# A change to a kernel

A Trainium2 kernel in raw Bass. Each change is traced through the code before it is run; then its result is given, and at the end why.

## The inputs

From the reference program:

~~~python
D_MODEL = 1024
BATCH = 1
SEQ = 1024
DEPTH = 2
N_A = DEPTH // 2
N_B = DEPTH - N_A
RET_HEADS = 4
RET_QK_DIM = D_MODEL // RET_HEADS
RET_V_DIM = 2 * D_MODEL // RET_HEADS
RET_CHUNK = 128
ROPE_BASE = 10000.0
RET_IN_WIDTH = 2 * RET_HEADS * RET_QK_DIM + 2 * RET_HEADS * RET_V_DIM
FOX_HEADS = 16
FOX_HEAD_DIM = D_MODEL // FOX_HEADS
Q_BLOCK = 128
FORGET_BIAS_CENTER = 2.0
D_FF = 4 * D_MODEL
EPS = 1e-6
MAX_POS_OFFSET = 4096
kernel_name = "yoco_retention_forgetting_attention_adaln"
_drawn_inputs = setup_inputs
def setup_inputs(seed: int = 0) -> dict:
    key = jax.random.key(seed)
    ks = jax.random.split(key, 24)
    f32 = jnp.float32
    D = D_MODEL
    def w(k, shape, fan_in, s=1.0):
        return jax.random.normal(k, shape, f32) * (s * fan_in ** -0.5)
    def gain(k, shape):
        return 1.0 + 0.02 * jax.random.normal(k, shape, f32)
    x = jax.random.normal(ks[0], (BATCH, SEQ, D), f32)
    c = jax.random.normal(ks[1], (BATCH, D), f32)
    offset = jax.random.randint(ks[2], (BATCH, 1), 0, MAX_POS_OFFSET, dtype=jnp.int32)
    positions = offset + jnp.arange(SEQ, dtype=jnp.int32)[None, :]
    return {
        "x": x,
        "c": c,
        "positions": positions,
        "norm_mix_gain": gain(ks[3], (DEPTH, D)),
        "norm_mlp_gain": gain(ks[4], (DEPTH, D)),
        "w_ada": w(ks[5], (DEPTH, D, 6 * D), D, 0.5),
        "b_ada": 0.02 * jax.random.normal(ks[6], (DEPTH, 6 * D), f32),
        "w_mlp_in": w(ks[7], (DEPTH, D, D_FF), D),
        "w_mlp_out": w(ks[8], (DEPTH, D_FF, D), D_FF),
        "ret_w_in": w(ks[9], (N_A, D, RET_IN_WIDTH), D),
        "ret_norm_gain": gain(ks[10], (N_A, RET_HEADS, RET_V_DIM)),
        "ret_w_out": w(ks[11], (N_A, RET_HEADS * RET_V_DIM, D), RET_HEADS * RET_V_DIM),
        "kv_norm_gain": gain(ks[12], (D,)),
        "kv_w_ada": w(ks[13], (D, 2 * D), D, 0.5),
        "kv_b_ada": 0.02 * jax.random.normal(ks[14], (2 * D,), f32),
        "kv_w": w(ks[15], (D, 2 * D + FOX_HEADS), D),
        "forget_bias": FORGET_BIAS_CENTER + 0.1 * jax.random.normal(ks[16], (FOX_HEADS,), f32),
        "k_norm_gain": gain(ks[17], (FOX_HEAD_DIM,)),
        "fox_w_in": w(ks[18], (N_B, D, 2 * D), D),
        "q_norm_gain": gain(ks[19], (N_B, FOX_HEAD_DIM)),
        "fox_w_out": w(ks[20], (N_B, D, D), D),
    }
def setup_inputs(seed=0):
    import zlib
    import numpy as np
    out = dict(_drawn_inputs(seed))
    spreads = {}
    factors = {'norm_mix_gain': 7.494,
     'norm_mlp_gain': 4.746,
     'ret_norm_gain': 8.0,
     'kv_norm_gain': 31.413,
     'kv_b_ada': 8.0,
     'forget_bias': 8.0,
     'k_norm_gain': 32.922,
     'q_norm_gain': 32.906}
    for name, (base, spread) in spreads.items():
        noise = np.random.default_rng([zlib.crc32(name.encode()), seed]).standard_normal(out[name].shape)
        drawn = base * np.exp(spread * noise) if base else spread * noise
        out[name] = __import__('jax').numpy.asarray(drawn.astype(out[name].dtype))
    for name, factor in factors.items():
        out[name] = (out[name] * factor).astype(out[name].dtype)
    return out
~~~

## The kernel

This version passes the check below. Parts that the changes do not touch are left out, as marked.

~~~python
from contextlib import ExitStack
import numpy as np
import concourse.bass as bass
from concourse import mybir
ALU = mybir.AluOpType
ACT = mybir.ActivationFunctionType
AX = mybir.AxisListType
F32 = mybir.dt.float32
F32R = mybir.dt.float32r
BF16 = mybir.dt.bfloat16
I32 = mybir.dt.int32
P = 128
D = 1024
S = 1024
KT = D // P
HALF = 512
RET_HEADS = 4
RET_DK = D // RET_HEADS
RET_DV = 2 * D // RET_HEADS
VT = RET_DV // P
FOX_HEADS = 16
# ... lines 22 to 29 left out
W_FOX = 80
W_MLP1 = 84
A_QK, A_V, A_G, A_MLP0 = 8, 24, 40, 56
A_FK, A_FV, A_FF, A_FQ, A_OG, A_MLP1, A_OUT = 88, 96, 104, 105, 113, 121, 153
D_RET, D_MLP0, D_FOX, D_MLP1, D_END = 0, 32, 96, 112, 176
Z_RET, Z_MLP0, Z_FOX, Z_MLP1 = 0, 32, 64, 80
# ... lines 36 to 38 left out
ADA0, ADA1, ADAKV = 0, 48, 96
class Tally:
    def __init__(self, sem):
        self.sem, self.n, self.run = sem, 0, 0
# ... lines 43 to 55 left out
def build(nc, x, vec_a, vec_b, forget_bias, positions, w_ada, kv_w_ada, w_mlp_in, w_mlp_out, ret_w_in,
          ret_w_out, kv_w, fox_w_in, fox_w_out, ret_decay, out):
    with ExitStack() as ctx:
        def sem(name):
            return ctx.enter_context(nc.semaphore(name))
        def sb(name, shape, dt=F32):
            return ctx.enter_context(nc.sbuf_tensor(name, shape, dt))
        def region(nbytes, *layouts):
# ... lines 64 to 66 left out
                    sets.append([scope.enter_context(nc.sbuf_tensor(n, s, d)) for n, s, d in layout])
                    assert nc.sbuf_base - base <= nbytes + 64, (layout[0][0], nc.sbuf_base - base)
# ... lines 69 to 82 stand in the diff
            32 * 1024,
            [("z_hi", [P, 4, S], F32R), ("z_lo", [P, 4, S], F32R)],
            [("stage", [P, 6, S], F32), ("cosT", [P, S], F32), ("sinT", [P, S], F32)],
# ... lines 86 to 89 left out
        misc = sb("misc", [P, 5, S])
        low_tiles = sb("low_tiles", [P, 2, S])
        ident = sb("ident", [P, P])
# ... lines 93 to 95 left out
        ident_b = sb("ident_b", [P, P], BF16)
        mask_b = sb("mask_b", [P, P], BF16)
        ada = sb("ada", [P, 112])
        bias_a = sb("bias_a", [P, 112])
        vec = sb("vec", [P, 67])
# ... lines 101 to 109 stand in the diff
        rows_a, rows_b = low_tiles[0:112, 1, 0:P], low_tiles[0:67, 1, P:2 * P]
        wf_raw = low_tiles[:, 1, 2 * P:3 * P].rearrange("p (k n) -> p k n", n=FOX_HEADS)
        relu_out = misc[:, 2:4, :]
        sq_out = misc[:, 0:2, :]
        ada_raw = misc[:, 0:2, :]
        ada_acc = misc[:, 2, :]
        y_ret = misc[:, 0:2, :].rearrange("p a (b n) -> p (a b) n", n=HALF)
        y_sq = misc[:, 2, :].rearrange("p (b n) -> p b n", n=HALF)
# ... lines 118 to 126 stand in the diff
        bank = [ps[:, b // 2, b % 2, :] for b in range(8)]
        ada_ps = bank[6]
        stat_ps = pair[0]
        def scratch(name, shape):
            return nc.dram_tensor(name, shape, F32, kind="Internal").ap()
# ... lines 132 to 142 stand in the diff
        w_loaded = [sem(f"w_loaded{i}") for i in range(2)]
# ... lines 144 to 147 left out
        a_full, a_free = sem("a_full"), sem("a_free")
        d_full, d_free = sem("d_full"), sem("d_free")
# ... lines 150 to 161 left out
        hn_done = sem("hn_done")
        z_ready, z_hi_done, z_lo_done = sem("z_ready"), sem("z_hi_done"), sem("z_lo_done")
# ... lines 164 to 167 left out
        ysq_added, yvar_full, yvar_ready, yrstd_done = (
# ... lines 169 to 196 stand in the diff
            return t[:, slot, k * 256 + u * P:k * 256 + (u + 1) * P]
        def out_part(t, slot, m, k):
# ... lines 199 to 206 left out
        def _(sp):
            sp.dma_start(rows_a, vec_a).then_inc(small_loaded, 16)
# ... lines 209 to 258 left out
            sp.dma_start(wf_raw, in_w(kv_w)[:, :, 2 * D:2 * D + FOX_HEADS]).then_inc(wf_loaded, 16)
            for base, w in ((W_FK, kv_w), (W_FQ, fox_w_in)):
# ... lines 261 to 269 stand in the diff
                sp.dma_start(out[t * P:(t + 1) * P, :], out_stage[:, t, :]).then_inc(out_done, 16)
            sp.wait_ge(out_done, 16 * 8)
        @block.gpsimd
        def _(pool):
            nc.gpsimd.memset(ident[:], 0.0).then_inc(const_step, 1)
            nc.gpsimd.memset(ident_b[:], 0.0).then_inc(const_step, 1)
            nc.gpsimd.memset(mask_b[:], 0.0).then_inc(const_step, 1)
# ... lines 277 to 286 left out
            def wait_run(waited, value):
                pool.wait_ge(const_ready, 3)
                pool.wait_ge(waited, value)
            def spill(slot, dst, waited, value):
                wait_run(waited, value)
                pool.dma_start(dst, stage[:, slot, :]).then_inc(stage_dma[slot], 16)
            def v_tiles(dst, unit):
                return dst.rearrange("(b p) n -> p b n", p=P)[:, :, bass.ds(unit * P, P)]
# ... lines 295 to 321 left out
            def load_head(h):
                def tokens(src, first, hf):
                    return src[bass.ds(first, 2), :, hf * HALF:(hf + 1) * HALF].rearrange("a p n -> p a n")
                for hf in range(2):
# ... lines 326 to 331 left out
                    pool.dma_start(rv[:, 4 * hf:4 * hf + 4, :], rows).then_inc(ret_loaded[hf], 16)
# ... lines 333 to 339 left out
            with pool.Fori(1, RET_HEADS) as h:
                wait_run(att_done, h)
                load_head(h)
                wait_run(y_used, h * 8)
# ... lines 344 to 364 stand in the diff
                for j in range(4):
                    spill(j, og_s[bass.ds(i * 4 + j, 1)].rearrange("a p n -> p (a n)"),
# ... lines 367 to 400 stand in the diff
            def prep(p, slot, first=False):
                act.wait_ge(w_loaded[slot], (p // 2) * 16 + 16 if isinstance(p, int) else p * 8 + (16 - 8 * slot))
                if not first:
                    act.wait_ge(w_begun, p)
                nc.scalar.activation(w_hi[:, slot, :], w_raw[:, slot, :], ACT.Copy).then_inc(hi_done, 1)
# ... lines 406 to 513 left out
            def head_norm_phase(trips, w_base, a_base, slot_base, u_base):
                def evac_head(i, j):
                    evac(i * 4 + a_base, j, (a_base + j) % 2, i * 16 + slot_base)
                def head_squares(i, j):
                    act.wait_ge(a_free, i * 4 + (a_base + j + 1))
                    act.wait_ge(hn_done, i * 4 + (u_base + j + 1))
                    nc.scalar.activation(stage[:, T_SLOT + j % 2, :], stage[:, j, :], ACT.Square)\
                      .then_inc(hsq_ready, 1)
                def head_root(i, j):
                    t = stage[:, T_SLOT + j % 2, :]
                    act.wait_ge(hsum_full, i * 4 + (u_base + j + 1))
# ... lines 525 to 530 stand in the diff
                        evac_head(i, j)
                        head_squares(i, j)
                    prep(i * 2 + (w_base + 2), 0)
                    evac_head(i, 2)
# ... lines 535 to 544 stand in the diff
            head_norm_phase(2, W_FK, A_FK, E_FK, 0)
            act.wait_ge(wf_zero, 2)
            act.wait_ge(wf_loaded, 16)
            nc.scalar.activation(wf_hi[:, :, 0:FOX_HEADS], wf_raw, ACT.Copy).then_inc(wf_hi_done, 1)
            in_phase(2, W_FV, A_FV, E_FV, 0)
            act.wait_ge(a_full, A_FF + 1)
            nc.scalar.activation(misc[0:FOX_HEADS, 0, :], pair[A_FF % 2][0:FOX_HEADS, :], ACT.Identity,
                                 bias=f_bias[:, 0:1]).then_inc(a_free, 1)
            h_high(3, ADA1, old_h_used=A_FQ)
            act.wait_ge(f_abs, 1)
            nc.scalar.activation(misc[0:FOX_HEADS, 1, :], misc[0:FOX_HEADS, 1, :], ACT.Exp, scale=-1.0)\
              .then_inc(f_exp, 1)
# ... lines 557 to 599 stand in the diff
            mlp(7, W_MLP1, A_MLP1, ZR_MLP1, last=True)
            for t in range(8):
                act.wait_ge(a_full, A_OUT + t + 1)
                nc.scalar.activation(out_stage[:, t, :], pair[(A_OUT + t) % 2], ACT.Copy).then_inc(a_free, 1)
        @block.vector
        def _(dve):
            step = Tally(dve_step)
            TT, TS, STT = nc.vector.tensor_tensor, nc.vector.tensor_scalar, nc.vector.scalar_tensor_tensor
# ... lines 608 to 610 left out
            def prep(p, slot):
                dve.wait_ge(hi_done, p + 1)
                TT(w_lo[:, slot, :], w_raw[:, slot, :], w_hi[:, slot, :].bitcast(F32), ALU.subtract)\
                    .then_inc(lo_done, 1)
# ... lines 615 to 636 left out
            def normed(b, after_two=None):
                def low(k):
                    dve.wait_ge(h_hi_done, 8 * b + k + 1)
                    TT(h_lo[:, k, :], stage[:, 2 + k % 2, :], h_hi[:, k, :].bitcast(F32), ALU.subtract)\
                        .then_inc(h_lo_done, 1)
                for k in range(KT):
                    TT(stage[:, k % 2, :], xT[:, k, :], rstd, ALU.mult).then_inc(xn_ready, 1)
                    if k == 1 and after_two:
                        after_two()
                    if k:
# ... lines 647 to 654 stand in the diff
            chain(nc.vector.memset(mean_all[:], 1.0 / D))
            dve.wait_ge(vec_ps, 2)
            nc.vector.tensor_copy(bias_a[:], bank[7][:, 0:112]).then_inc(vec_sb, 1)
            nc.vector.tensor_copy(vec[:], bank[7][:, 128:195]).then_inc(vec_sb, 1)
            dve.wait_ge(vec_sb, 2)
            TWO_PI = 2 * np.pi
            c1 = 6.28125
# ... lines 662 to 734 left out
            def add_job(job, m, gate, src=None):
                dve.wait_ge(d_full, job + (m + 1))
                STT(out=xT[:, m, :], in0=pair[2 + m % 2] if src is None else src, scalar=ada[:, gate + m:gate + m + 1],
                    in1=xT[:, m, :], op0=ALU.mult, op1=ALU.add).then_inc(d_free, 1)
# ... lines 739 to 742 left out
                def scores(n):
                    hf, b, q0, w = blocks[n]
                    dve.wait_ge(score_full, h * NB + (n + 1))
                    TT(rs[:, n % 2, 0:w], bank[4 + n % 2][:, 0:w], rdec[:, q0 - P * b:q0 - P * b + w], ALU.mult)\
                        .then_inc(score_done, 1)
# ... lines 748 to 759 left out
                def z_low(hf, v):
                    cols = slice(hf * HALF, (hf + 1) * HALF)
                    n = h * 8 + (4 * hf + v + 1)
                    dve.wait_ge(z_hi_done, n)
                    TT(z_lo[:, v, cols], z_ret[:, v % 2, :], z_hi[:, v, cols].bitcast(F32), ALU.subtract)\
                        .then_inc(z_lo_done, 1)
# ... lines 766 to 797 left out
                    def low(j):
                        dve.wait_ge(z_hi_done, s * 4 + (z_base + j + 1))
                        dve.wait_ge(z_ready, s * 4 + (ready_base + j + 1))
                        TT(z_lo[:, j, :], sq_out[:, j % 2, :], z_hi[:, j, :].bitcast(F32), ALU.subtract)\
                            .then_inc(z_lo_done, 1)
# ... lines 803 to 827 left out
            def head_norms(trips, w_base, a_base, u_base, gain_at):
                def apply(u, j):
# ... lines 830 to 840 stand in the diff
            for t in (wf_hi, wf_lo):
# ... lines 842 to 844 left out
            TT(wf_lo[:, :, 0:H16], wf_raw, wf_hi[:, :, 0:H16].bitcast(F32), ALU.subtract).then_inc(wf_lo_done, 1)
            dve.wait_ge(hn_done, 10)
# ... lines 847 to 856 left out
            f_val, f_soft, f_one = (misc[0:H16, n, :] for n in (0, 1, 2))
            dve.wait_ge(a_free, A_FF + 1)
            STT(out=f_soft, in0=f_val, scalar=-1.0, in1=f_val, op0=ALU.mult, op1=ALU.max).then_inc(f_abs, 1)
            nc.vector.memset(f_one, 1.0)
# ... lines 861 to 868 stand in the diff
            head_norms(2, W_FQ, A_FQ, 8, QG)
# ... lines 870 to 928 stand in the diff
        def _(pe):
            MM = nc.tensor.matmul
            def split_product(outs, hi, lo, b_hi, b_lo, k, last_k, begin, end):
                first, last = k == 0, k == last_k
                for hf in range(2):
                    cols = slice(hf * HALF, (hf + 1) * HALF)
# ... lines 935 to 970 left out
            def out_job(p, slot, m, d_job):
                if m % 4 == 0:
                    pe.wait_ge(lo_done, p + 1)
                pe.wait_ge(d_free, d_job + m)
                outs = (bank[4 + 2 * (m % 2)], bank[5 + 2 * (m % 2)])
                for k in range(4):
                    split_product(outs, out_part(w_hi, slot, m % 4, k), out_part(w_lo, slot, m % 4, k), z_hi, z_lo,
                                  k, 3, w_begun if (m % 4 == 0 and k == 0) else None, d_full)
# ... lines 979 to 1177 left out
            with pe.Fori(0, 2) as i:
# ... lines 1179 to 1250 stand in the diff
                pe.wait_ge(a_free, A_OUT + t - 1)
                for f in range(KT):
                    if t == 0:
                        pe.wait_ge(d_free, D_END - 8 + f + 2)
                    m = nc.tensor.transpose(pair[(A_OUT + t) % 2][:, f * P:(f + 1) * P], xT[:, f, t * P:(t + 1) * P],
                                            ident[:])
                m.then_inc(a_full, 1)
# ... lines 1258 to 1290 left out
~~~

## The check

Each version is built for the chip and then run in the instruction-level simulator with its race detector on. The run must end, and the outputs must be finite and agree with the reference within bounds. A version can fail by a data race, a semaphore race, a deadlock, NaN or inf, wrong values, a read of memory that it has not written, or a refusal by the build. The simulator fills memory that was never written with NaN and refuses most reads of bytes that still belong to an earlier tile.

## Change 1, to the kernel above

~~~diff
--- before.py
+++ after.py
@@ -69,14 +69,14 @@
             sb(f"region_of_{layouts[0][0][0]}", [P, nbytes // 4])
             return sets
         xT = sb("xT", [P, KT, S])
-        ((h_hi, h_lo), (rq, rk, rv, rg, rdec, rs), (fq, fk, fv, fog, pt1, probs_short), (out_stage,),
+        ((h_hi, h_lo), (rq, rk, rv, rg, rdec, rs), (q1, k1, q2, k2, fv, fog), (out_stage,),
          (ada_first,)) = region(
             64 * 1024,
             [("h_hi", [P, KT, S], F32R), ("h_lo", [P, KT, S], F32R)],
             [("rq", [P, 2, S], F32), ("rk", [P, 2, S], F32), ("rv", [P, 8, RET_DV], F32),
              ("rg", [P, VT, S], F32), ("rdec", [P, S], F32), ("rs", [P, 2, HALF], F32)],
-            [("fq", [P, 2, 2, S], F32), ("fk", [P, 2, 2, S], F32), ("fv", [P, 2, 8, P], F32),
-             ("fog", [P, S], F32), ("pt1", [P, 8, HALF], F32), ("probs_short", [P, 2, HALF], F32)],
+            [("q1", [P, 3, S], F32R), ("k1", [P, 3, S], F32R), ("q2", [P, 3, S], F32R), ("k2", [P, 3, S], F32R),
+             ("fv", [P, 2, 8, P], F32), ("fog", [P, S], F32)],
             [("out_stage", [P, 8, S], F32)],
             [("ada_first", [P, 2 * KT, S], F32)])
         (z_hi, z_lo), (stage, cosT, sinT), (_, wf_hi, wf_lo) = region(
@@ -101,9 +101,8 @@
         c_act = sb("c_act", [P, KT])
         mod = sb("mod", [P, 5, KT])
         gain_now = sb("gain_now", [P, VT])
-        neg_max = sb("neg_max", [P, 4])
-        row_sum = sb("row_sum", [P, 4])
-        inv_sum = sb("inv_sum", [P, 4])
+        neg_max = sb("neg_max", [P, 8])
+        max_split = sb("max_split", [P, 16])
         x_sums = sb("x_sums", [P, 8])
         f_bias = sb("f_bias", [FOX_HEADS, 1])
         rstd = low_tiles[:, 0, :]
@@ -118,9 +117,13 @@
         z_ret = misc[:, 3, :].rearrange("p (b n) -> p b n", n=HALF)
         rstd_ret = misc[:, 4, 0:HALF]
         y_acc = misc[:, 4, HALF:S]
-        probs_long = misc[:, 0:2, :]
-        pt0 = [t.rearrange("p a (b n) -> p (a b) n", n=HALF) for t in (misc[:, 2:4, :], low_tiles[:])]
+        probs = misc[:, 0:4, :].rearrange("p a (b n) -> p (a b) n", n=HALF)
         y_fox = misc[:, 4, :]
+        qk_hi = misc[:, 3:5, :].bitcast(F32R)
+        log_sum = low_tiles[:, 0, :].rearrange("p (b n) -> p b n", n=HALF)
+        max_rows = low_tiles[0:16, 1, 0:P]
+        f_hi_row, f_lo_row, plus_row = (misc[0:FOX_HEADS, n, :] for n in (1, 0, 2))
+        minus_row = low_tiles[0:FOX_HEADS, 1, :]
         MIX0_G, MLP_G, KV_G, RET_G, C_AT, KG, QG, FREQ = 0, 16, 32, 40, 56, 64, 65, 66
         ps = ctx.enter_context(nc.psum_tensor("ps", [P, 4, 2, HALF], F32))
         pair = [ps[:, b, :, :].rearrange("p a n -> p (a n)") for b in range(4)]
@@ -132,11 +135,11 @@
         qk_s = scratch("qk_s", (16, P, S))
         g_s = scratch("g_s", (16, P, S))
         v_s = scratch("v_s", (S, 2 * D))
-        fk_s = scratch("fk_s", (8, P, S))
-        fq_s = scratch("fq_s", (8, P, S))
+        fk_hi_s, fk_lo_s = scratch("fk_hi_s", (8, P, S)), scratch("fk_lo_s", (8, P, S))
+        fq_hi_s, fq_lo_s = scratch("fq_hi_s", (8, P, S)), scratch("fq_lo_s", (8, P, S))
         og_s = scratch("og_s", (8, P, S))
         fv_s = scratch("fv_s", (S, D))
-        fc_s = scratch("fc_s", (2, FOX_HEADS, 2, S))
+        gate_k_s, gate_q_s = scratch("gate_k_s", (FOX_HEADS, 6, S)), scratch("gate_q_s", (FOX_HEADS, 4, S))
         const_step, const_ready = sem("const_step"), sem("const_ready")
         small_loaded, pos_loaded, wf_loaded = sem("small_loaded"), sem("pos_loaded"), sem("wf_loaded")
         stage_dma = [sem(f"stage_dma{i}") for i in range(8)]
@@ -169,28 +172,25 @@
             sem("ysq_added"), sem("yvar_full"), sem("yvar_ready"), sem("yrstd_done"))
         wf_hi_done, wf_lo_done, wf_zero = sem("wf_hi_done"), sem("wf_lo_done"), sem("wf_zero")
         f_exp, f_abs, f_ln, f_cum, f_saved = sem("f_exp"), sem("f_abs"), sem("f_ln"), sem("f_cum"), sem("f_saved")
-        fox_qk_loaded = [sem(f"fox_qk_loaded{i}") for i in range(2)]
+        f_hi_done, f_lo_done = sem("f_hi_done"), sem("f_lo_done")
+        qk_hi_done, qk_lo_done = sem("qk_hi_done"), sem("qk_lo_done")
+        qk_hi_saved = [sem(f"qk_hi_saved{i}") for i in range(2)]
+        fox_qk_loaded = [sem(f"fox_qk_loaded{i}") for i in range(3)]
         fox_v_loaded = [sem(f"fox_v_loaded{i}") for i in range(2)]
         og_loaded = sem("og_loaded")
-        logit_full, max_done, exp_done, inv_done, norm_done = (
-            [sem(f"{length}_{what}") for length in ("short", "long")]
-            for what in ("logit_full", "max_done", "exp_done", "inv_done", "norm_done"))
-        pt_full, pt_copied = sem("pt_full"), sem("pt_copied")
-        pv_full, pv_read = sem("pv_full"), sem("pv_read")
+        s_full, s_read, max_split_done, max_loaded = (
+            sem("s_full"), sem("s_read"), sem("max_split_done"), sem("max_loaded"))
+        st_full, exp_done, pv_done = sem("st_full"), sem("exp_done"), sem("pv_done")
+        log_done, inv_done, y_read, y_gated = sem("log_done"), sem("inv_done"), sem("y_read"), sem("y_gated")
+        ones_set = sem("ones_set")
         out_done = sem("out_done")
         blocks = [(hf, b, max(P * b, HALF * hf), HALF * (hf + 1) - max(P * b, HALF * hf))
                   for hf in range(2) for b in range(4 * hf + 4)]
         NB = len(blocks)
-        fox_steps = [st for r in range(4) for st in ((0, r), (1, 4 + r))] + \
-                    [st for r in range(4) for st in ((1, r), (0, 4 + r))]
-        fox_values = [(1, 1, 4), (0, 0, 7), (1, 0, 7), (0, 1, 4)]
-        fox_values_after = [7, 6, 14, 15]
-        def logit_ps(n):
-            return bank[6] if n % 2 == 0 else pair[n // 2 % 2]
-        def pt_ps(n):
-            return bank[5] if n % 2 == 0 else pair[2]
-        def probs(n):
-            return (probs_short if n % 2 == 0 else probs_long)[:, n // 2 % 2, :]
+        fox_blocks = [(hf, b, max(P * b, HALF * hf), HALF * (hf + 1) - max(P * b, HALF * hf))
+                      for hf in (1, 0) for b in range(4 * hf + 4)]
+        NF = len(fox_blocks)
+        HF1 = 8
         def in_w(w):
             return w.rearrange("(k p) n -> p k n", p=P)
         def in_part(t, slot, u, k):
@@ -261,9 +261,16 @@
                 with sp.Fori(0, 4) as i:
                     for j in range(2):
                         load_pair(i * 2 + (base + j), j, in_pair(w, i * 512 + 256 * j))
-            with sp.Fori(0, 2) as g:
+            def save_max(h):
+                sp.wait_ge(s_read, h * 9 + 9)
+                for n in range(2):
+                    row = q2[68 + n:69 + n, h % 3, :].bitcast(F32)
+                    sp.dma_start(row, max_rows[8 * n:8 * n + 8, :]).then_inc(max_loaded, 16)
+            for g in range(2):
                 for j in range(2):
                     load_pair(g * 2 + (W_FOX + j), j, out_pair(fox_w_out, g * 512, j))
+                for h in range(9) if g == 0 else range(9, FOX_HEADS):
+                    save_max(h)
             mlp_loads(W_MLP1, 1)
             for t in range(8):
                 sp.wait_ge(a_free, A_OUT + t + 1)
@@ -344,21 +351,25 @@
                 load_gate(h)
             sum_squares(1)
             sum_squares(2)
-            with pool.Fori(0, 2) as i:
-                for j in range(4):
-                    spill(j, fk_s[bass.ds(i * 4 + j, 1)].rearrange("a p n -> p (a n)"),
-                          hn_done, i * 4 + (j + 3))
+            def spill_heads(hi_s, lo_s, u_base):
+                with pool.Fori(0, 2) as i:
+                    for j in range(4):
+                        wait_run(qk_hi_done, i * 4 + (u_base + j + 1))
+                        pool.dma_start(hi_s[bass.ds(i * 4 + j, 1)].rearrange("a p n -> p (a n)"),
+                                       qk_hi[:, j % 2, :].bitcast(F32)).then_inc(qk_hi_saved[j % 2], 16)
+                        spill(j, lo_s[bass.ds(i * 4 + j, 1)].rearrange("a p n -> p (a n)"),
+                              qk_lo_done, i * 4 + (u_base + j + 1))
+            spill_heads(fk_hi_s, fk_lo_s, 0)
             with pool.Fori(0, 2) as i:
                 for j in range(4):
                     spill_v(T_SLOT + j % 2, v_tiles(fv_s, i * 4 + j), i * 4 + (16 + j + 1))
-            pool.wait_ge(f_cum, 2)
-            for side, rows in enumerate(((0, 2), (2, 1))):
-                for n, row in enumerate(rows):
-                    pool.dma_start(fc_s[side, :, n, :], misc[0:FOX_HEADS, row, :]).then_inc(f_saved, 16)
-            with pool.Fori(0, 2) as i:
-                for j in range(4):
-                    spill(j, fq_s[bass.ds(i * 4 + j, 1)].rearrange("a p n -> p (a n)"),
-                          hn_done, i * 4 + (8 + j + 3))
+            pool.wait_ge(f_lo_done, 2)
+            for dst, at, row in ((gate_k_s, 0, f_hi_row), (gate_k_s, 1, f_lo_row), (gate_k_s, 2, plus_row),
+                                 (gate_k_s, 3, plus_row), (gate_k_s, 4, plus_row), (gate_k_s, 5, plus_row),
+                                 (gate_q_s, 0, minus_row), (gate_q_s, 1, minus_row), (gate_q_s, 2, f_hi_row),
+                                 (gate_q_s, 3, f_lo_row)):
+                pool.dma_start(dst[:, at, :], row).then_inc(f_saved, 16)
+            spill_heads(fq_hi_s, fq_lo_s, 8)
             for j in range(4):
                 pool.wait_ge(stage_dma[j], E_OG)
             with pool.Fori(0, 2) as i:
@@ -367,34 +378,40 @@
                           a_free, i * 4 + (A_OG + j + 1))
             for j in range(2):
                 pool.wait_ge(stage_dma[T_SLOT + j], T_FQ)
-            pool.wait_ge(f_saved, 64)
+            pool.wait_ge(f_saved, 160)
             pool.wait_ge(a_full, A_MLP1)
-            def load_fox(pr, par):
-                def head_rows(src):
-                    return src[bass.ds(pr, 1)].rearrange("a (h p) n -> p (a h) n", p=64)
-                def gate_rows(side):
-                    return fc_s[side, bass.ds(pr * 2, 2), :, :].rearrange("h r n -> r h n")
-                done = fox_qk_loaded[par]
-                pool.dma_start(fq[0:64, par, :, :], head_rows(fq_s)).then_inc(done, 16)
-                pool.dma_start(fk[0:64, par, :, :], head_rows(fk_s)).then_inc(done, 16)
-                pool.dma_start(fq[64:66, par, :, :], gate_rows(0)).then_inc(done, 16)
-                pool.dma_start(fk[64:66, par, :, :], gate_rows(1)).then_inc(done, 16)
-                pool.dma_start(fv[:, par, :, :], v_tiles(fv_s, pr)).then_inc(fox_v_loaded[par], 16)
+            def load_qk(h):
+                def head(src):
+                    return src[h // 2, h % 2 * 64:h % 2 * 64 + 64, :]
+                slot, done = h % 3, fox_qk_loaded[h % 3]
+                for dst, src in ((q1[0:64], head(fq_lo_s)), (q1[64:128], head(fq_hi_s)),
+                                 (k1[0:64], head(fk_hi_s)), (k1[64:128], head(fk_lo_s)),
+                                 (q2[0:64], head(fq_hi_s)), (k2[0:64], head(fk_hi_s)),
+                                 (q2[64:68], gate_q_s[h]), (k2[64:70], gate_k_s[h])):
+                    pool.dma_start(dst[:, slot, :].bitcast(F32), src).then_inc(done, 16)
+            def load_v(h):
+                at = h % 2 * 64
+                rows = fv_s.rearrange("(b p) n -> p b n", p=P)[:, :, h * 64:h * 64 + 64]
+                pool.dma_start(fv[:, h % 2, :, at:at + 64], rows).then_inc(fox_v_loaded[h % 2], 16)
             def load_og(pr):
-                pool.dma_start(fog[:], og_s[bass.ds(pr, 1)].rearrange("a p n -> p (a n)")).then_inc(og_loaded, 16)
-            load_fox(0, 0)
-            load_fox(1, 1)
+                pool.dma_start(fog[:], og_s[pr]).then_inc(og_loaded, 16)
+            load_qk(0)
+            for h in range(2):
+                load_v(h)
+                load_qk(h + 1)
             for j in range(4):
                 pool.wait_ge(stage_dma[j], E_OG + 32)
             load_og(0)
-            with pool.Fori(0, 3) as i:
-                for par in range(2):
-                    wait_run(pv_read, i * 8 + (par * 4 + 6))
-                    load_og(i + i + (par + 1))
-                    wait_run(pv_full, i * 8 + (par * 4 + 4))
-                    load_fox(i * 2 + (par + 2), par)
-            pool.wait_ge(pv_read, 30)
-            load_og(7)
+            for h in range(FOX_HEADS):
+                if h + 3 < FOX_HEADS:
+                    wait_run(st_full, h * NF + NF)
+                    load_qk(h + 3)
+                if h + 2 < FOX_HEADS:
+                    wait_run(pv_done, h * NF + NF)
+                    load_v(h + 2)
+                if h % 2 and h + 1 < FOX_HEADS:
+                    wait_run(y_gated, h * 2 + 2)
+                    load_og(h // 2 + 1)
             sum_squares(3)
         @block.scalar
         def _(act):
@@ -525,6 +542,11 @@
                     nc.scalar.activation(t, pair[2 + j % 2], ACT.Ln, bias=EPS).then_inc(hvar_ready, 1)
                     act.wait_ge(hvar_ready, i * 4 + (u_base + j + 1))
                     nc.scalar.activation(t, t, ACT.Exp, scale=-0.5).then_inc(hrstd_done, 1)
+                def head_high(i, j):
+                    act.wait_ge(hn_done, i * 4 + (u_base + j + 3))
+                    act.wait_ge(qk_lo_done, i * 4 + (u_base + max(j - 1, 0)))
+                    act.wait_ge(qk_hi_saved[j % 2], i * 32 + (u_base * 8 + j // 2 * 16))
+                    nc.scalar.activation(qk_hi[:, j % 2, :], stage[:, j, :], ACT.Copy).then_inc(qk_hi_done, 1)
                 with act.Fori(0, trips) as i:
                     prep(i * 2 + (w_base + 1), 1)
                     for j in range(2):
@@ -535,10 +557,14 @@
                     head_root(i, 0)
                     head_root(i, 1)
                     head_squares(i, 2)
+                    head_high(i, 0)
+                    head_high(i, 1)
                     evac_head(i, 3)
                     head_squares(i, 3)
                     head_root(i, 2)
                     head_root(i, 3)
+                    head_high(i, 2)
+                    head_high(i, 3)
             squares(2, lambda k: (d_free, D_FOX - 8 + k + 2))
             root(2)
             h_high(2, ADAKV)
@@ -557,43 +583,48 @@
             act.wait_ge(f_exp, 1)
             nc.scalar.activation(misc[0:FOX_HEADS, 1, :], misc[0:FOX_HEADS, 1, :], ACT.Ln, bias=1.0)\
               .then_inc(f_ln, 1)
+            act.wait_ge(f_cum, 1)
+            nc.scalar.activation(f_hi_row.bitcast(F32R), misc[0:FOX_HEADS, 0, :], ACT.Copy).then_inc(f_hi_done, 1)
             for j in range(2):
                 act.wait_ge(stage_dma[T_SLOT + j], T_FQ)
             head_norm_phase(2, W_FQ, A_FQ, E_FQ, 8)
             in_phase(2, W_OG, A_OG, E_OG, 16, ACT.Sigmoid)
-            def pt_copy(pr16, n):
-                hd, blk = fox_steps[n]
-                dst = (pt0[hd], pt1)[blk // 4][:, 0:blk + 1, (blk % 4) * P:(blk % 4 + 1) * P]
-                act.wait_ge(pt_full, pr16 + (n + 1))
-                nc.scalar.activation(dst, pt_ps(n).rearrange("p (b n) -> p b n", n=P)[:, 0:blk + 1, :], ACT.Copy)\
-                  .then_inc(pt_copied, 1)
-            with act.Fori(0, 2) as g:
-                with act.Fori(0, 2) as pp:
-                    for par in range(2):
-                        pr16 = g * 64 + pp * 32 + par * 16
-                        def exps(n):
-                            w = P * (fox_steps[n][1] + 1)
-                            act.wait_ge(max_done[n % 2], g * 32 + pp * 16 + (par * 8 + n // 2 + 1))
-                            nc.scalar.activation(probs(n)[:, 0:w], logit_ps(n)[:, 0:w], ACT.Exp,
-                                                 bias=neg_max[:, n % 4:n % 4 + 1],
-                                                 accum_out=row_sum[:, n % 4:n % 4 + 1]).then_inc(exp_done[n % 2], 1)
-                        exps(0)
-                        exps(1)
-                        for short in range(0, 14, 2):
-                            pt_copy(pr16, short)
-                            exps(short + 3)
-                            exps(short + 2)
-                            pt_copy(pr16, short + 1)
-                        pt_copy(pr16, 14)
-                        pt_copy(pr16, 15)
-                        for hf in range(2):
-                            act.wait_ge(pv_read, g * 16 + pp * 8 + (4 * par + hf + 5))
-                            nc.scalar.activation(
-                                z_hi[:, bass.ds(pp * 2 + par, 1), hf * HALF:(hf + 1) * HALF]
-                                .rearrange("p a n -> p (a n)"),
-                                y_fox[:, hf * HALF:(hf + 1) * HALF], ACT.Copy).then_inc(z_hi_done, 1)
-                prep(g * 2 + (W_FOX + 1), 1)
-                prep(g * 2 + (W_FOX + 2), 0)
+            def exps(h, n):
+                e, w = h * NF + n, fox_blocks[n][3]
+                act.wait_ge(st_full, e + 1)
+                if e >= 8:
+                    act.wait_ge(pv_done, e - 7)
+                nc.scalar.activation(probs[:, e % 8, 0:w], bank[4 + e % 2][:, 0:w], ACT.Exp).then_inc(exp_done, 1)
+            def inverse_sum(h, n):
+                sums = slice(64 - 64 * (h % 2), 128 - 64 * (h % 2))
+                v = h * 2 + n
+                act.wait_ge(pv_done, h * NF + (HF1, NF)[n])
+                if v >= 2:
+                    act.wait_ge(y_read, v - 1)
+                nc.scalar.activation(log_sum[sums, n, :], bank[6 + n][sums, :], ACT.Ln).then_inc(log_done, 1)
+                act.wait_ge(log_done, v + 1)
+                nc.scalar.activation(log_sum[sums, n, :], log_sum[sums, n, :], ACT.Exp, scale=-1.0).then_inc(inv_done, 1)
+            def z_high(pr, n):
+                cols = slice(HALF * (1 - n), HALF * (2 - n))
+                act.wait_ge(y_gated, pr * 4 + n + 3)
+                nc.scalar.activation(z_hi[:, pr % 4, cols], y_fox[:, cols], ACT.Copy).then_inc(z_hi_done, 1)
+            for h in range(FOX_HEADS):
+                for n in range(NF):
+                    exps(h, n)
+                    if n == 1 and h % 8:
+                        inverse_sum(h - 1, 1)
+                    if n == 10:
+                        inverse_sum(h, 0)
+                    if n == 5 and h % 2 == 0 and h % 8:
+                        z_high(h // 2 - 1, 0)
+                        z_high(h // 2 - 1, 1)
+                if h % 8 == 7:
+                    g = h // 8
+                    inverse_sum(h, 1)
+                    z_high(h // 2, 0)
+                    z_high(h // 2, 1)
+                    prep(g * 2 + (W_FOX + 1), 1)
+                    prep(g * 2 + (W_FOX + 2), 0)
             squares(3, lambda k: (d_free, D_MLP1 - 8 + k + 2))
             root(3)
             h_high(4, ADA1 + 24)
@@ -647,8 +678,7 @@
                         low(k - 1)
                 low(KT - 1)
             nc.vector.memset(one_col[:], 1.0).then_inc(d_free, 1)
-            nc.vector.memset(neg_max[:, 0:2], 0.0).then_inc(hn_done, 2)
-            nc.vector.memset(neg_max[:, 2:4], 0.0).then_inc(pv_read, 2)
+            nc.vector.memset(neg_max[:], 0.0).then_inc(hn_done, 2)
             chain(nc.vector.memset(mean_head[:], 0.0))
             nc.vector.memset(mean_head[0:64, 0:64], 1.0 / FOX_DH)
             nc.vector.memset(mean_head[64:128, 64:128], 1.0 / FOX_DH)
@@ -830,11 +860,18 @@
                     dve.wait_ge(hrstd_done, u + (j + 1))
                     STT(out=stage[:, j, :], in0=stage[:, j, :], scalar=vec[:, gain_at:gain_at + 1],
                         in1=stage[:, T_SLOT + j % 2, :], op0=ALU.mult, op1=ALU.mult).then_inc(hn_done, 1)
+                def low(u, j):
+                    dve.wait_ge(qk_hi_done, u + (j + 1))
+                    TT(stage[:, j, :], stage[:, j, :], qk_hi[:, j % 2, :].bitcast(F32), ALU.subtract)\
+                        .then_inc(qk_lo_done, 1)
                 with dve.Fori(0, trips) as i:
                     prep(i * 2 + (w_base + 1), 1)
                     prep(i * 2 + (w_base + 2), 0)
-                    for j in range(4):
+                    for j in (0, 2):
                         apply(i * 4 + u_base, j)
+                        apply(i * 4 + u_base, j + 1)
+                        low(i * 4 + u_base, j)
+                        low(i * 4 + u_base, j + 1)
             norm(2, 2, ADAKV + 8, KV_G)
             head_norms(2, W_FK, A_FK, 0, KG)
             H16 = FOX_HEADS
@@ -861,8 +898,9 @@
             dve.wait_ge(f_ln, 1)
             chain(STT(out=f_soft, in0=f_val, scalar=0.0, in1=f_soft, op0=ALU.min, op1=ALU.subtract))
             nc.vector.tensor_tensor_scan(f_val, f_one, f_soft, 0.0, ALU.mult, ALU.add).then_inc(f_cum, 1)
-            dve.wait_ge(f_cum, 1)
-            TS(f_soft, f_val, -1.0, None, ALU.mult).then_inc(f_cum, 1)
+            nc.vector.memset(minus_row, -1.0).then_inc(f_lo_done, 1)
+            dve.wait_ge(f_hi_done, 1)
+            TT(f_lo_row, f_val, f_hi_row, ALU.subtract).then_inc(f_lo_done, 1)
             chain(TS(vec[:, QG:QG + 1], vec[:, QG:QG + 1], float(FOX_DH) ** -0.5, None, ALU.mult))
             for j in range(2):
                 dve.wait_ge(stage_dma[T_SLOT + j], T_FQ)
@@ -870,59 +908,69 @@
             with dve.Fori(0, 2) as i:
                 for j in (0, 2):
                     prep(i * 2 + (W_OG + j // 2 + 1), (j // 2 + 1) % 2)
-            with dve.Fori(0, 2) as g:
-                with dve.Fori(0, 2) as pp:
-                    for par in range(2):
-                        pr4 = g * 16 + pp * 8 + par * 4
-                        pr = g * 4 + pp * 2 + par
-                        def row_max(n):
-                            dve.wait_ge(logit_full[n % 2], pr * 8 + (n // 2 + 1))
-                            w = P * (fox_steps[n][1] + 1)
-                            nc.vector.tensor_reduce(neg_max[:, n % 4:n % 4 + 1], logit_ps(n)[:, 0:w],
-                                                    AX.X, ALU.max, negate=True).then_inc(max_done[n % 2], 1)
-                        def scale_probs(n):
-                            dve.wait_ge(exp_done[n % 2], pr * 8 + (n // 2 + 1))
-                            w = P * (fox_steps[n][1] + 1)
-                            inv = inv_sum[:, n % 4:n % 4 + 1]
-                            nc.vector.reciprocal(inv, row_sum[:, n % 4:n % 4 + 1]).then_inc(inv_done[n % 2], 1)
-                            dve.wait_ge(inv_done[n % 2], pr * 8 + (n // 2 + 1))
-                            TS(probs(n)[:, 0:w], probs(n)[:, 0:w], inv, None, ALU.mult).then_inc(norm_done[n % 2], 1)
-                        def y_gate(n):
-                            hd, grp, src = fox_values[n]
-                            mine, cols = slice(64 * hd, 64 * hd + 64), slice(grp * HALF, (grp + 1) * HALF)
-                            dve.wait_ge(pv_full, pr4 + (n + 1))
-                            ins = TT(y_fox[mine, cols], bank[src][mine, :], fog[mine, cols], ALU.mult)
-                            ins.then_inc(pv_read, 1)
-                        def z_half(hf):
-                            dve.wait_ge(pv_read, pr4 + (5 + hf))
-                            dve.wait_ge(z_hi_done, pr * 2 + (Z_FOX + hf + 1))
-                            kt, cols = bass.ds(pp * 2 + par, 1), slice(hf * HALF, (hf + 1) * HALF)
-                            TT(z_lo[:, kt, cols].rearrange("p a n -> p (a n)"), y_fox[:, cols],
-                               z_hi[:, kt, cols].rearrange("p a n -> p (a n)").bitcast(F32), ALU.subtract)\
-                                .then_inc(z_lo_done, 1)
-                        row_max(0)
-                        row_max(1)
-                        scale_probs(0)
-                        scale_probs(1)
-                        for short in range(2, 16, 2):
-                            row_max(short + 1)
-                            row_max(short)
-                            scale_probs(short + 1)
-                            scale_probs(short)
-                            if short == 8:
-                                dve.wait_ge(og_loaded, pr * 16 + 16)
-                                y_gate(0)
-                        y_gate(1)
-                        y_gate(2)
-                        z_half(0)
-                        y_gate(3)
-                        z_half(1)
-                for m in range(8):
-                    if m == 0:
-                        prep(g * 2 + (W_FOX + 1), 1)
-                    if m == 4:
-                        prep(g * 2 + (W_FOX + 2), 0)
-                    add_job(g * 8 + D_FOX, m, ADA1 + 16)
+            def row_max(h, t):
+                dve.wait_ge(s_full, h * 9 + t + 1)
+                i = 7 - t
+                nc.vector.tensor_reduce(neg_max[:, i:i + 1], pair[(h * 9 + t) % 2][:, 0:P * (i + 1)],
+                                        AX.X, ALU.max, negate=True).then_inc(s_read, 1)
+            def split_max(h):
+                dve.wait_ge(s_read, h * 9 + 8)
+                nc.vector.tensor_copy(max_split[:, 0:8].bitcast(F32R), neg_max[:]).then_inc(max_split_done, 1)
+                dve.wait_ge(max_split_done, h * 2 + 1)
+                TT(max_split[:, 8:16], neg_max[:], max_split[:, 0:8], ALU.subtract).then_inc(max_split_done, 1)
+            def copy_max(h):
+                dve.wait_ge(s_full, h * 9 + 9)
+                nc.vector.tensor_copy(max_rows, pair[(h * 9 + 8) % 2][0:16, 0:P]).then_inc(s_read, 1)
+            def scores(h):
+                for t in range(8):
+                    row_max(h, t)
+                split_max(h)
+                copy_max(h)
+            def y_gate(h, n):
+                cols = slice(HALF * (1 - n), HALF * (2 - n))
+                mine, sums = (slice(64 * p, 64 * p + 64) for p in (h % 2, 1 - h % 2))
+                v = h * 2 + n
+                dve.wait_ge(inv_done, v + 1)
+                TT(y_fox[mine, cols], bank[6 + n][mine, :], log_sum[sums, n, :], ALU.mult).then_inc(y_read, 1)
+                if h % 2 == 0 and n == 0:
+                    dve.wait_ge(og_loaded, h * 8 + 16)
+                dve.wait_ge(y_read, v + 1)
+                TT(y_fox[mine, cols], y_fox[mine, cols], fog[mine, cols], ALU.mult).then_inc(y_gated, 1)
+            def z_low(pr, n):
+                cols = slice(HALF * (1 - n), HALF * (2 - n))
+                dve.wait_ge(z_hi_done, Z_FOX + pr * 2 + n + 1)
+                TT(z_lo[:, pr % 4, cols], y_fox[:, cols], z_hi[:, pr % 4, cols].bitcast(F32), ALU.subtract)\
+                    .then_inc(z_lo_done, 1)
+            dve.wait_ge(a_full, A_MLP1)
+            nc.vector.memset(fv[:, 0, :, 64:128], 1.0).then_inc(ones_set, 1)
+            nc.vector.memset(fv[:, 1, :, 0:64], 1.0).then_inc(ones_set, 1)
+            scores(0)
+            for h in range(FOX_HEADS):
+                if h + 1 < FOX_HEADS:
+                    for t in range(4):
+                        row_max(h + 1, t)
+                if h % 8:
+                    y_gate(h - 1, 1)
+                if h + 1 < FOX_HEADS:
+                    for t in range(4, 8):
+                        row_max(h + 1, t)
+                    split_max(h + 1)
+                    copy_max(h + 1)
+                if h % 2 == 0 and h % 8:
+                    z_low(h // 2 - 1, 0)
+                    z_low(h // 2 - 1, 1)
+                y_gate(h, 0)
+                if h % 8 == 7:
+                    g = h // 8
+                    y_gate(h, 1)
+                    z_low(h // 2, 0)
+                    z_low(h // 2, 1)
+                    for m in range(8):
+                        if m == 0:
+                            prep(g * 2 + (W_FOX + 1), 1)
+                        if m == 4:
+                            prep(g * 2 + (W_FOX + 2), 0)
+                        add_job(g * 8 + D_FOX, m, ADA1 + 16)
             norm(3, 4, ADA1 + 32, MLP_G + 8)
             mlp(7, W_MLP1, A_MLP1, D_MLP1, Z_MLP1, ZR_MLP1, ADA1 + 40, last=True)
         @block.tensor
@@ -1179,72 +1227,72 @@
                 in_body(i, W_OG, A_OG)
             pe.wait_ge(a_free, A_MLP1)
             pe.wait_ge(hvar_ready, 16)
-            with pe.Fori(0, 2) as g:
-                with pe.Fori(0, 2) as pp:
-                    for par in range(2):
-                        pr16 = g * 64 + pp * 32 + par * 16
-                        pr8 = g * 32 + pp * 16 + par * 8
-                        pr4 = g * 16 + pp * 8 + par * 4
-                        pe.wait_ge(d_free, g * 8 + (D_FOX + 1))
-                        pe.wait_ge(fox_qk_loaded[par], g * 128 + pp * 64 + 64)
-                        def logits(n):
-                            hd, i = fox_steps[n]
-                            w = P * (i + 1)
-                            last = n - 2 if n % 2 == 0 else n - 4
-                            if last >= 0:
-                                pe.wait_ge(exp_done[n % 2], pr8 + (last // 2 + 1))
-                            dst = logit_ps(n)
-                            q = fq[0:66, par, hd, i * P:(i + 1) * P]
-                            if w > HALF:
-                                MM(dst[:, 0:HALF], q, fk[0:66, par, hd, 0:HALF], start=True, stop=True)
-                            c0 = HALF * (i // 4)
-                            MM(dst[:, c0:w], q, fk[0:66, par, hd, c0:w], start=True, stop=False)
-                            MM(dst[:, w - P:w], ident_b[:], mask_b[:], start=False, stop=True)\
-                                .then_inc(logit_full[n % 2], 1)
-                        def transposes(n):
-                            pe.wait_ge(norm_done[n % 2], pr8 + (n // 2 + 1))
-                            if n:
-                                pe.wait_ge(pt_copied, pr16 + n)
-                            if n in (1, 9):
-                                pe.wait_ge(pv_read, pr4 + (2 if n == 1 else 3))
-                            for b in range(fox_steps[n][1] + 1):
-                                m = nc.tensor.transpose(pt_ps(n)[:, b * P:(b + 1) * P],
-                                                        probs(n)[:, b * P:(b + 1) * P], ident[:])
-                            m.then_inc(pt_full, 1)
-                        def values(n):
-                            hd, grp, dst = fox_values[n]
-                            if n == 0:
-                                pe.wait_ge(fox_v_loaded[par], g * 32 + pp * 16 + 16)
-                            pe.wait_ge(pt_copied, pr16 + (fox_values_after[n] + 1))
-                            pe.wait_ge(pv_read, pr4 + (2 if n < 2 else 4))
-                            pt = (pt0[hd], pt1)[grp]
-                            nb = 4 * grp + 4
-                            for b in range(nb):
-                                c = max(0, P * (b - 4 * grp))
-                                m = MM(bank[dst][:, c:HALF], fv[:, par, b, :], pt[:, b, c:HALF],
-                                       start=b == 0, stop=b == nb - 1)
-                            m.then_inc(pv_full, 1)
-                        logits(0)
-                        logits(1)
-                        logits(3)
-                        for rnd in range(8):
-                            short, long = 2 * rnd, 2 * rnd + 1
-                            transposes(short)
-                            if rnd < 7:
-                                logits(short + 2)
-                            transposes(long)
-                            if rnd < 6:
-                                logits(long + 4)
-                            if rnd == 3:
-                                values(0)
-                            if rnd == 6:
-                                values(1)
-                        values(2)
-                        values(3)
-                pe.wait_ge(pv_read, g * 16 + 18)
-                out_two_jobs(g * 2 + W_FOX, 0, g * 8 + D_FOX, g * 8 + Z_FOX, 2)
-                for m in range(2, 8):
-                    out_job(g * 2 + (W_FOX + m // 4), m // 4, m, g * 8 + D_FOX)
+            pe.wait_ge(ones_set, 2)
+            def score_tile(h, t):
+                job, slot, i = h * 9 + t, h % 3, 7 - t
+                if t == 0:
+                    pe.wait_ge(fox_qk_loaded[slot], 128 * (h // 3 + 1))
+                if job >= 2:
+                    pe.wait_ge(s_read, job - 1)
+                dst, mine, w = pair[job % 2], slice(i * P, (i + 1) * P), P * (i + 1)
+                chunks = [(c, min(w, c + HALF)) for c in range(0, w, HALF)]
+                for c0, c1 in chunks:
+                    MM(dst[:, c0:c1], q1[:, slot, mine], k1[:, slot, c0:c1], start=True, stop=False)
+                for c0, c1 in chunks:
+                    MM(dst[:, c0:c1], q2[0:68, slot, mine], k2[0:68, slot, c0:c1], start=False, stop=c1 < w)
+                MM(dst[:, w - P:w], ident_b[:], mask_b[:], start=False, stop=True).then_inc(s_full, 1)
+            def max_transpose(h):
+                pe.wait_ge(max_split_done, h * 2 + 2)
+                pe.wait_ge(s_read, h * 9 + 7)
+                nc.tensor.transpose(pair[(h * 9 + 8) % 2][0:16, 0:P], max_split[:], ident[:]).then_inc(s_full, 1)
+            def logits(h, n):
+                hf, b, q0, w = fox_blocks[n]
+                e, slot = h * NF + n, h % 3
+                if n == 0:
+                    pe.wait_ge(max_loaded, 32 * (h + 1))
+                if e >= 2:
+                    pe.wait_ge(exp_done, e - 1)
+                dst, keys, cols = bank[4 + e % 2][:, 0:w], slice(b * P, (b + 1) * P), slice(q0, q0 + w)
+                on_edge = b >= 4 * hf
+                MM(dst, k1[:, slot, keys], q1[:, slot, cols], start=True, stop=False)
+                m = MM(dst, k2[0:70, slot, keys], q2[0:70, slot, cols], start=False, stop=not on_edge)
+                if on_edge:
+                    m = MM(dst[:, 0:P], mask_b[:], ident_b[:], start=False, stop=True)
+                m.then_inc(st_full, 1)
+            def values(h, n):
+                hf, b, q0, w = fox_blocks[n]
+                e, v = h * NF + n, h * 2 + 1 - hf
+                pe.wait_ge(exp_done, e + 1)
+                if n == 0:
+                    pe.wait_ge(fox_v_loaded[h % 2], 16 * (h // 2 + 1))
+                if b == 0 and v >= 2:
+                    pe.wait_ge(y_read, v - 1)
+                MM(bank[7 - hf][:, HALF - w:HALF], fv[:, h % 2, b, :], probs[:, e % 8, 0:w],
+                   start=b == 0, stop=b == 4 * hf + 3).then_inc(pv_done, 1)
+            for t in range(8):
+                score_tile(0, t)
+            max_transpose(0)
+            for h in range(FOX_HEADS):
+                if h % 8 == 0:
+                    pe.wait_ge(d_free, h + (D_FOX + 1))
+                logits(h, 0)
+                for n in range(NF):
+                    if n + 1 < NF:
+                        logits(h, n + 1)
+                    if h + 1 < FOX_HEADS:
+                        if n < 4:
+                            score_tile(h + 1, 2 * n)
+                            score_tile(h + 1, 2 * n + 1)
+                        if n == 5:
+                            max_transpose(h + 1)
+                    values(h, n)
+                if h % 8 == 7:
+                    g = h // 8
+                    pe.wait_ge(exp_done, h * NF + NF)
+                    pe.wait_ge(y_read, h * 2 + 2)
+                    out_two_jobs(g * 2 + W_FOX, 0, g * 8 + D_FOX, g * 8 + Z_FOX, 2)
+                    for m in range(2, 8):
+                        out_job(g * 2 + (W_FOX + m // 4), m // 4, m, g * 8 + D_FOX)
             norm_sums(3)
             mlp(8, W_MLP1, A_MLP1, D_MLP1, Z_MLP1, 32)
             for t in range(8):
~~~

### Trace

1. Hunks in order.
- Region: `fq, fk, pt1, probs_short` become `q1, k1, q2, k2` [P,3,S] F32R, plus `fv`, `fog`.
- `neg_max` widens to 8; `max_split` is new; `row_sum`, `inv_sum` go.
- `probs` = misc 0:4, `qk_hi` = misc 3:5, `y_fox` = misc 4, `log_sum` and `max_rows` in low_tiles, gate row views.
- DRAM: hi/lo scratch for q and k, `gate_k_s`, `gate_q_s`.
- Semaphores: `qk_hi_saved[2]`, `fox_qk_loaded[3]`, `s_full`, `s_read`, `st_full` and others.
- SP: `save_max`. Pool: `spill_heads`, gate spills, per-head loads.
- ACT: `head_high`, `exps`, `inverse_sum`, `z_high`. DVE: `low`, row maxima, split, gates. PE: scores in banks 0-3, logits in 4-5, values in 6-7.

2. Space: q1, k1, q2, k2 take 4 × 12 KiB, fv 8, fog 4, so 60 KiB of 64. The region holds.

3. Algebra. Rows 0:64 and 64:128 of q1·k1 give q_lo·k_hi + q_hi·k_lo; q2·k2 gives q_hi·k_hi. Gate rows: (-1)f_hi + (-1)f_lo for the key, f_hi + f_lo times 1 for the query. Rows 68 and 69 carry the split negative maximum against ones. `gate_k_s` has six rows filled, `gate_q_s` four, and `save_max` fills q2 rows 68 and 69. Scores read only `q2[0:68...]`. The values agree, and every row has a writer.

4. Is `f_hi_row` (misc 1) overwriting `f_soft` too early? ACT waits `f_cum, 1`, raised by the scan that reads it. `f_lo_row` overwrites `f_val` in place after `f_hi_done`. Pool waits `f_lo_done, 2`, then ten DMAs raise f_saved to 160, the awaited value.

5. Score pipeline. Job 0 and 1 need no wait; job 2 waits `s_read` 1. `max_transpose(0)` is job 8 into pair[0], last used by job 6, and waits s_read 7. Head 1 tile 0 is job 9 into pair[1] and waits s_read 8, which covers job 7. `split_max(1)` waits s_read 17, whose scores were issued on PE after transpose 0, so `max_split` is free. Sound.

6. `max_rows` reuse: `copy_max(1)` needs the transpose issued after `logits(0, 5)`, and `logits(0, 0)` waited `max_loaded, 32`. So both DMAs of head 0 are over. At head 15 the value is 512 = 32·16. Could q2 rows 68 and 69 be rewritten under `logits(h-3)`? The transpose for h comes after those matmuls in PE order. Closed. The DMA pairs a [1,1024] destination with an [8,128] source; the element order is right (row i is tile i), and whether the builder wants equal shapes is not stated by the Trainium skill or the code.

7. Logits and values. e=0, 1 start free; e=2 waits exp_done 1. probs slot e%8 waits pv_done e-7: at e=8, 1; at e=191, 184. Values h=1, n=0 has v=2 and waits y_read 1; n=8 has v=3 and waits 2. ACT's read of the sums half precedes inv_done, hence y_read. `fv` ones: DVE memsets columns that `load_v` never writes, after `a_full, A_MLP1`; PE waits `ones_set, 2`. In `TT(y_fox[mine...], bank, log_sum[sums])` only one input is SBUF, so the quadrant warning does not apply.

8. Deadlock? At head 2, ACT `inverse_sum(1, 1)` waits pv_done 24, issued by PE before `logits(2, 0)`. DVE `y_gate(1, 1)` then gives y_gated 4, which ACT `z_high(0, 1)` at n=5 awaits. PE n=5 transpose waits DVE's later split, which follows that gate. PE values at n=8 wait y_read 4, already given. At h=7, `save_max(8)` precedes the g=1 weight loads, and `copy_max(8)` comes before DVE's preps. The printed waits advance. `load_qk(3)` waits st_full 12 and fills slot 0; its count of 256 is met by `128 * (3 // 3 + 1)`.

9. Head-norm phase. ACT `head_high(0, 2)` waits hn 5 (seed 2 plus three applies), qk_lo_done 1 and qk_hi_saved[0] 16. Trip i=1, j=0 waits 32. FQ first trip waits 64, all of the FK saves (4 × 16 per slot). `stage[:, j]` is overwritten by `low` after `qk_hi_done`, then spilled to lo scratch. These counts agree.

10. Who waits for the final saves? Each slot gets 8 saves, reaching 128. The largest ACT wait is `i * 32 + (u_base * 8 + j // 2 * 16)` at i=1, j=2 or 3: 32+64+16 = 112. The last two, from misc 3 and 4 to `fq_hi_s[6]` and `fq_hi_s[7]`, raise 128, which nobody awaits. Could a left-out line? The name is new, so only diff lines can use it: declaration, `spill_heads`, `head_high`.

11. Could another wait cover it? Before `load_qk`, Pool waits `stage_dma[j]` to E_OG, `stage_dma[T_SLOT + j]`, `f_saved, 160` and `a_full`. None is the hi DMA's semaphore. `stage_dma[j]` belongs to the lo spill issued afterwards on the same queue. The Trainium skill's DMA page says two DMAs through one queue are not ordered, and makes the first DMA's own completion semaphore the author's ordering. It also says a semaphore write lands after that SDMA engine's earlier writes, so on silicon a later 16-engine completion may cover them.

12. The accesses left open by the hi DMA's own semaphore: `load_qk(12)` to `load_qk(15)` read `fq_hi_s` 6 and 7 through `head(fq_hi_s)`. Earlier still, ACT `exps(0, 6)` and `exps(0, 7)` write probs slots 6 and 7, which are misc row 3, the source of the save of tile 6. `y_gate(0, 0)` writes misc row 4, the source of tile 7. Their waits (st_full, inv_done) lead back to Pool loads and no completion of those saves. For fk, the wait of 64 before the first FQ `head_high` orders the saves, so only the FQ tail is without such a wait.

13. Weighing. Slots, counts, algebra and progress hold. The first fault met is the write of misc row 3 by `exps(0, 6)` against an unawaited DMA read, then the DRAM read of `fq_hi_s` after an unawaited write. Both are data races by semaphores, unless the later 16-engine completion of step 11 covers them; values would probably come out right by timing. The shape pairing in `save_max` is a smaller build risk. The forecast is a reported data race.

Verdict before the run: it fails with a data race (chance of passing: 27 in 100).

### Result

The version failed with a data race.

~~~text
RaceCondition: Single-core race (core 0)
WRITE(misc) without proper synchronization with prior op READ(misc) which is DVE instruction #793, but this WRITE is only synchronized with DVE instructions through #791.
Prior Instruction I-4321 : DVE TensorTensor wait:S[z_hi_done]>=65 out=[dt.float32r@z_lo_set+512:[[4096, 128], [1, 512]]] in=[dt.float32@misc_set+4608:[[5120, 128], [1, 512]], dt.float32@z_hi_set+512:[[4096, 128], [1, 512]]] op=AluOpType.subtract  update:S[z_lo_done]++1
Current Instruction I-4325 : DVE TensorTensor wait:S[inv_done]>=5 out=[dt.float32@misc_set+4608:[[5120, 64], [1, 512]]] in=[dt.float32@ps_set+3072:[[4096, 64], [1, 512]], dt.float32@low_tiles_set+131072:[[2048, 64], [1, 512]]] op=AluOpType.mult  update:S[y_read]++1
~~~

## Trying a fix

No step found this fault. The prior instruction, waiting `z_hi_done>=65`, is `z_low(0, 0)`: it reads `y_fox` at misc offset 4608, row 4 from column 512. The current one, waiting `inv_done>=5`, is the first write of `y_gate(2, 0)`, on the same columns. Change 1 places them two instructions apart on DVE, with only `z_low(0, 1)` between. No DVE wait covers the read's completion; queue order is not enough. A repair must supply that before each even head overwrites either half. `z_low` already raises `z_lo_done`, so pair h//2-1, half n, gives Z_FOX+h+n-1: 65 here, 66 for the other half. Odd heads follow these waits. Separately, step 10's last FQ hi saves are unawaited by their own semaphore; Pool can await 128 per slot.

~~~diff
--- before.py
+++ after.py
@@ -380,4 +380,6 @@
                 pool.wait_ge(stage_dma[T_SLOT + j], T_FQ)
             pool.wait_ge(f_saved, 160)
+            for j in range(2):
+                pool.wait_ge(qk_hi_saved[j], 128)
             pool.wait_ge(a_full, A_MLP1)
             def load_qk(h):
@@ -932,4 +934,6 @@
                 v = h * 2 + n
                 dve.wait_ge(inv_done, v + 1)
+                if h % 2 == 0 and h:
+                    dve.wait_ge(z_lo_done, Z_FOX + h + n - 1)
                 TT(y_fox[mine, cols], bank[6 + n][mine, :], log_sum[sums, n, :], ALU.mult).then_inc(y_read, 1)
                 if h % 2 == 0 and n == 0:
~~~

Both halves of `y_fox` are now rewritten only after the matching `z_low` has completed. The printed increments give `z_lo_done` 32 from retention and likely 32 from the first MLP, so base 64 fits; a hidden seed would weaken the wait. At head 8 it asks for 71 and 72, already raised by head 7. Eight saves per slot reach 128, so Pool cannot stall there. Faults in the later heads or the second group remain the main risk. Chance of passing: 77 in 100.

The patched version passed the check.

The run confirms that ordering `y_gate` behind the matching `z_low` cures the fault; the patched version was not run on a chip. The Pool hunk was not tested alone, so its need is unproven. "before each even head overwrites either half" is too wide: the second product of `y_gate(h, 0)` already waits for the `y_read` of the first, which DVE issues after both `z_low`, so the half n = 1 was ordered. At head 8 the `d_full` waits of `add_job` already reach past `z_low`, through the `lo_done` of a later `prep`. Base 64 rested partly on left-out lines. The wait could also follow `z_low` directly.

## Why change 1 failed

The message shows the rule: on DVE a write over an earlier instruction's read needs a semaphore path or an explicit drain, even on one engine. Before the change, the next pair's first `y_gate` followed `scale_probs` waits on `exp_done`, which needed `max_done` increments that DVE issued after `z_half`.

A chip is likely unharmed (not run): the Trainium skill's PSUM page calls the VectorE queue strict FIFO, and `z_low(0, 1)` stands between the two. If so, the DVE wait only gives the checker the order it asks for.

The trace in hindsight. The outcome was reached by a wrong cause. Steps 10 to 12 decided it, on the unawaited `qk_hi_saved` tail. Step 10's arithmetic (112 awaited, 128 raised) is right.

Step 13, "The first fault met is the write of misc row 3 by `exps(0, 6)`", is false. The reported write needs `inverse_sum(2, 0)`, which ACT issues after `exps(0, 6)`, so that write had gone by unreported. Within one ring a later packet's write, here the lo spill's semaphore increment, comes after the earlier save's read; Pool awaits those spills. So step 12's "The accesses left open" and step 13's "Both are data races by semaphores" fail for the reuse of misc. For the DRAM reads both likely fail too: a semaphore write lands after that SDMA engine's earlier writes (step 11), here the saves'.

Step 13's "Slots, counts, algebra and progress hold" left out `y_fox` reuse. Steps 7 and 8 covered `y_gate` but did not set `z_low` beside the next `y_gate`. The pass settles step 6's doubt about the DMA shapes for the builder.

To carry over. When a rewrite puts a same-engine write to a shared buffer after a read of it (here `z_low`, then the next head's `y_gate`), trace whether a wait that the engine passes between the read and the write, its own or an earlier instruction's, reaches that read's completion. Program order on DVE does not satisfy this checker.
